# A change to a kernel

A Trainium2 kernel in raw Bass. Each change is traced through the code before it is run; then its result is given, and at the end why.

## The inputs

From the reference program:

~~~python
D_MODEL = 2048
BATCH = 1
SEQ = 256
DEPTH = 2
GRID_W = 64
N_MIXERS = 2
HEAD_DIM = 128
A_HEADS = 16
A_KV_HEADS = 4
ROPE_THETA = 10000.0
A_Q_BLOCK = 128
A_QKV_WIDTH = (A_HEADS + 2 * A_KV_HEADS) * HEAD_DIM
B_GROUPS = ((128, 1), (512, 4), (2048, 16))
B_HEADS_PER_GROUP = 8
B_Q_BLOCK = 64
B_WIDTH = len(B_GROUPS) * B_HEADS_PER_GROUP * HEAD_DIM
B_QKV_WIDTH = 3 * B_WIDTH
REL_BUCKETS = 32
REL_MAX_DISTANCE = 1024
D_FF = 5632
CONV_WIDTH = 3
EPS = 1e-6
NEG_INF = -1e30
N_A_LAYERS = (DEPTH + 1) // 2
N_B_LAYERS = DEPTH // 2
N_MIXERS_2 = 4
GROUP_WIDTH = D_MODEL // N_MIXERS_2
MIX_WIDTH = N_MIXERS_2 * GROUP_WIDTH
N_HEADS = GROUP_WIDTH // HEAD_DIM
Q_BLOCK = 128
RMS_EPS = 1e-6
NEG_INF_2 = -1e30
CMP_LEN = 32
CMP_STRIDE = 16
CMP_HIDDEN = HEAD_DIM
SEL_LEN = 64
SEL_TOPN = 16
WINDOW = 512
FORCED_BONUS = 1e6
MLA_Q_RANK = 384
MLA_KV_RANK = 128
MLA_NOPE = 128
MLA_ROPE = 64
MLA_V = 128
IN_WIDTH = sum(width for _, width in IN_SPLITS)
_drawn_inputs = setup_inputs
def setup_inputs(seed=0):
    out = dict(first_inputs(seed))
    for name, value in second_inputs(seed + 1).items():
        if name != "x":
            out[name + "_2"] = value
    return out
def setup_inputs(seed=0):
    import zlib
    import numpy as np
    out = dict(_drawn_inputs(seed))
    spreads = {}
    factors = {'a_q_gain': 8.0,
     'a_k_gain': 8.0,
     'mix_norm': 6.259,
     'conv_b': 3.063,
     'post_norm_g_2': 2.674,
     'nsa_cmp_pos_k_2': 55.004,
     'nsa_cmp_pos_v_2': 7.559,
     'mla_q_norm_g_2': 8.0,
     'mla_kv_norm_g_2': 8.0}
    for name, (base, spread) in spreads.items():
        noise = np.random.default_rng([zlib.crc32(name.encode()), seed]).standard_normal(out[name].shape)
        drawn = base * np.exp(spread * noise) if base else spread * noise
        out[name] = jnp.asarray(drawn.astype(out[name].dtype))
    for name, factor in factors.items():
        out[name] = (out[name] * factor).astype(out[name].dtype)
    return out
~~~

## The kernel

This version passes the check below. Parts that the changes do not touch are left out, as marked.

~~~python
from contextlib import ExitStack
import concourse.bass as bass
import numpy as np
from concourse import mybir
F32 = mybir.dt.float32
F32R = mybir.dt.float32r
ALU = mybir.AluOpType
ACT = mybir.ActivationFunctionType
AX_X = mybir.AxisListType.X
P = 128
TB = 2
S = TB * P
D = 2048
KT = D // P
FF = 5632
FFC = FF // P
# ... lines 17 to 19 left out
RAW = 4
SPLIT = 2
AHEAD = 2
A_HEADS, A_KV = 16, 4
B_HEADS, B_GROUPS = 8, 3
H2 = 4
N_CMP = (S - 32) // 16 + 1
SKEW = P * (2 * S + 1)
# ... lines 28 to 32 left out
def weight_units(w):
    units = []
    def rows(m, k0, nk, c0, nc_):
# ... lines 36 to 42 left out
    def ffn(layer):
        done = 0
        for part in FFN_PARTS:
            for j in range(part // 2):
                for half in range(2):
                    for k in (0, 8):
                        units.append(rows(w["w_up"][layer], k, 8, half * FF + (done + 2 * j) * P, 256))
            by_column_group(w["w_down"][layer], done, part, (512,) * 4)
            done += part
# ... lines 52 to 65 left out
    for layer in range(2):
        c0 = 0
        for _, width, cgs in PARTS:
# ... lines 69 to 74 left out
def make_core(nc, w, ctx):
    c = Core()
    c.nc, c.w = nc, w
    c.units = weight_units(w)
# ... lines 79 to 81 left out
    def sb(name, shape, dt=F32):
        return ctx.enter_context(nc.sbuf_tensor(name, shape, dt))
    c.bank = [ctx.enter_context(nc.psum_tensor(f"bank{i}", [P, 512], F32)) for i in range(8)]
    c.raw = [sb(f"raw{i}", [P, UNIT]) for i in range(RAW)]
    c.high = [sb(f"high{i}", [P, UNIT], F32R) for i in range(SPLIT)]
    c.low = [sb(f"low{i}", [P, UNIT], F32R) for i in range(SPLIT)]
# ... lines 88 to 93 stand in the diff
    c.causal = sb("causal", [P, TB, S])
    c.gain = sb("gain", [P, 6 * KT])
    c.eps = sb("eps", [P, 1])
    c.conv_all = sb("conv", [P, 2 * 4 * 2 * FFC])
    c.conv = [c.conv_all[:, i * 8 * FFC:(i + 1) * 8 * FFC].rearrange("p (a k) -> p a k", a=4) for i in range(2)]
    c.small = [sb(f"small{i}", [P, 68]) for i in range(2)]
    c.arrived = [ctx.enter_context(nc.semaphore(f"w_arrived{i}")) for i in range(RAW)]
    c.w_high = ctx.enter_context(nc.semaphore("w_high"))
    c.w_low = ctx.enter_context(nc.semaphore("w_low"))
# ... lines 103 to 108 stand in the diff
    if src is None:
        if u >= len(c.units):
            return
        src = c.units[u]
    k, n = src.shape[1], src.shape[2]
    if u >= RAW:
        sp.wait_ge(c.w_low, u - RAW + 1 + i * per)
    dst = c.raw[u % RAW][:, 0:k * n].rearrange("p (k n) -> p k n", k=k)
    sp.dma_start(dst, src).then_inc(c.arrived[u % RAW], 16)
def split_high(c, act, u, i=0, per=0):
    if u >= len(c.units):
        return
    act.wait_ge(c.arrived[u % RAW], 16 * (u // RAW + 1) + i * (per // RAW * 16))
    if u >= SPLIT:
        act.wait_ge(c.w_used, u - SPLIT + 1 + i * per)
    n = c.units[u].shape[1] * c.units[u].shape[2]
    act.activation(c.high[u % SPLIT][:, 0:n], c.raw[u % RAW][:, 0:n], ACT.Copy).then_inc(c.w_high, 1)
def split_low(c, dve, u, i=0, per=0):
    if u >= len(c.units):
        return
    dve.wait_ge(c.w_high, u + 1 + i * per)
    n = c.units[u].shape[1] * c.units[u].shape[2]
    dve.tensor_tensor(c.low[u % SPLIT][:, 0:n], c.raw[u % RAW][:, 0:n],
                      c.high[u % SPLIT][:, 0:n].bitcast(F32), ALU.subtract).then_inc(c.w_low, 1)
# ... lines 133 to 142 left out
class Chain:
    def __init__(self, eng, sem):
        self.eng, self.sem, self.n = eng, sem, 0
# ... lines 146 to 149 left out
def stage(c):
    st = ExitStack()
    c.stages += 1
    tag = f"st{c.stages}_"
    def sb(name, shape, dt=F32):
        return st.enter_context(c.nc.sbuf_tensor(tag + name, shape, dt))
    before, c.sems = c.sems, ExitStack()
# ... lines 157 to 161 left out
    def sem(name):
        sems.append(c.sems.enter_context(c.nc.semaphore(tag + name)))
        return sems[-1]
    st.callback(end)
    return st, sb, sem
def preload(c, sp, pairs):
    if pairs and c.n_preloads:
        sp.wait_ge(c.preloaded, 16 * c.n_preloads)
    for dst, src in pairs:
        sp.dma_start(dst, src).then_inc(c.preloaded, 16)
        c.n_preloads += 1
def await_preloads(c, eng):
    eng.wait_ge(c.preloaded, 16 * c.n_preloads)
def setup_stage(c, consts):
# ... lines 176 to 238 stand in the diff
        xn = sb("xn", [P, TB, D])
        stat = sb("stat", [P, 4, TB])
        squared, summed, inverted, rooted = sem("squared"), sem("summed"), sem("inverted"), sem("rooted")
        scaled = [sem(f"scaled{t}") for t in range(TB)]
        turned, high = sem("turned"), sem("high")
        block = st.enter_context(c.nc.Block())
        @block.sync
        def _(sp):
            preload(c, sp, ahead)
        @block.scalar
        def _(act):
# ... lines 250 to 255 left out
                act.activation(xn[:, 1, cols], c.x[:, 1, cols], ACT.Copy, scale=stat[:, 3, 1:2]).then_inc(scaled[1], 1)
            for b in range(8):
                act.wait_ge(turned, b + 1)
                for k in range(2):
# ... lines 260 to 265 stand in the diff
            chain.link(dve.tensor_tensor_reduce(xn[:, 1, :], c.x[:, 1, :], c.x[:, 1, :], 1.0, 0.0, ALU.mult,
                                                ALU.add, stat[:, 0, 1:2]))
            dve.wait_ge(squared, 1)
            chain.link(dve.tensor_scalar(stat[:, 1, :], stat[:, 0, :], 1.0 / D, EPS, ALU.mult, ALU.add))
# ... lines 270 to 274 left out
            for b in range(8):
                dve.wait_ge(high, b + 1)
                for k in range(2):
                    kt = 2 * b + k
# ... lines 279 to 284 stand in the diff
                if b % 4 == 0:
                    for t in range(TB):
                        pe.wait_ge(scaled[t], b // 4 + 1)
                for k in range(2):
                    for t in range(TB):
                        kt = 2 * b + k
                        ins = pe.transpose(c.bank[b][:, k * S + t * P:k * S + (t + 1) * P],
                                           xn[:, t, kt * P:(kt + 1) * P], c.ident[:, :])
                ins.then_inc(turned, 1)
# ... lines 294 to 297 left out
        ins = pe.transpose(bank[0:wd, at:at + n], piece, c.ident[0:n, 0:n])
        at += n
    return ins
def take_job(act, job, bank):
    pieces, dst, factor = job
    src = bank[0:pieces[0].shape[1], 0:sum(p.shape[0] for p in pieces)]
    if factor is None:
        return act.activation(dst, src, ACT.Silu)
    return act.activation(dst, src, ACT.Copy, scale=factor)
class Side:
    def __init__(self, wait=0, lag=2):
        self.wait, self.lag = wait, lag
        self.before, self.scalar, self.vector, self.jobs = None, {}, {}, {}
def token_product(c, lhs, n_groups, per_group, take, row=None, ahead=(), make_side=None):
    st, sb, sem = stage(c)
    u0 = c.u0
    n = n_groups * per_group
    with st:
        taken = sem("taken")
        row_loaded = sem("row_loaded") if row else None
        side = make_side(sb, sem, taken) if make_side else Side()
        own, turned, cleared = (sem(x) for x in ("own", "turned", "cleared")) if make_side else (None,) * 3
# ... lines 320 to 323 left out
        block = st.enter_context(c.nc.Block())
# ... lines 325 to 327 left out
        def take_group(dve, g):
# ... lines 329 to 331 left out
            for t in range(TB):
                take(dve, g, c.bank[2 * (g % 2) + t], t).then_inc(taken, 1)
        @block.sync
        def _(sp):
            if row:
                broadcast_row(sp, row[0], row[1], row_loaded)
            for j in range(n):
                load_unit(c, sp, u0 + j + RAW)
                if j == n // 4:
                    preload(c, sp, ahead)
        @block.scalar
        def _(act):
# ... lines 344 to 346 left out
            def take_jobs(group):
                for i, (g, job) in enumerate(jobs):
                    if g == group:
                        act.wait_ge(turned, i + 1)
# ... lines 351 to 362 left out
        def _(dve):
# ... lines 364 to 366 left out
            def side_work(g, i):
                if g in side.vector and 0 <= i < len(side.vector[g]):
                    if i == 0:
                        dve.wait_ge(taken, 2 * (g + 1))
# ... lines 371 to 383 left out
        def _(pe):
            def transposes(group):
                for i, (g, job) in enumerate(jobs):
                    if g == group:
                        pe.wait_ge(taken, 2 * (g + 1))
# ... lines 389 to 392 left out
                        transpose_job(c, pe, job, c.bank[4 + i % 4]).then_inc(turned, 1)
            for g in range(n_groups):
                if g >= 2:
                    pe.wait_ge(taken, 2 * (g - 1))
# ... lines 397 to 412 left out
def add_to_x(c):
    def take(dve, g, bank, t):
        cols = c.x[:, t, g * 512:(g + 1) * 512]
        return dve.tensor_tensor(cols, bank[:, :], cols, ALU.add)
    return take
def h_chunk(c):
# ... lines 419 to 425 stand in the diff
        cv = sb("cv", [P, 2, 4, S])
        sg = sb("sg", [P, 2, 2, S])
        centred, conv, silu, gated, rounded, lowered, own, taken = (sem(x) for x in (
            "centred", "conv", "silu", "gated", "rounded", "lowered", "own", "taken"))
        block = st.enter_context(c.nc.Block())
        parts = []
        u = c.u0
        for part in FFN_PARTS:
            parts.append((u, (0 if not parts else parts[-1][1] + parts[-1][2]), part // 2, 4 * len(parts)))
# ... lines 435 to 441 left out
        def _(sp):
            for u0, s0, slabs, _ in parts:
                for j in range(4):
                    load_unit(c, sp, u0 + j + RAW)
                with sp.Fori(0, slabs // 2 - 1) as i:
                    for j in range(4, 12):
                        load_unit(c, sp, u0 + j + RAW, i, 8, columns(i * 2 + (j // 4 + 1), (j % 4) // 2, (j % 2) * 8, s0))
                for j in range(4 * (slabs - 1), 6 * slabs):
                    load_unit(c, sp, u0 + j + RAW)
        @block.scalar
        def _(act):
            def centre(n0, s0, i=0):
                par = n0 % 2
                for q in range(4):
                    ch = (q // 2) * FFC + 2 * (s0 + n0) + q % 2
                    act.activation(cv[:, par, q, :], c.bank[2 * par + q // 2][:, (q % 2) * S:(q % 2 + 1) * S],
                                   ACT.Identity, bias=taps[:, 3, bass.ds(i * 2 + ch, 1)],
                                   scale=taps[:, 1, bass.ds(i * 2 + ch, 1)]).then_inc(centred, 1)
            def after(j, u0, s0, n0, i=0):
# ... lines 461 to 463 left out
                elif j == 2:
                    act.wait_ge(conv, s0 + n0 + 3 + i)
                    g = cv[:, n0 % 2, 0:2, :]
                    act.activation(g, g, ACT.Silu).then_inc(silu, 1)
                elif j == 3:
                    act.wait_ge(gated, s0 + n0 + 1 + i)
                    act.activation(c.yh[:, bass.ds(i * 2 + 2 * n0, 2), :], sg[:, n0 % 2, :, :], ACT.Copy).then_inc(rounded, 1)
            split_high(c, act, parts[0][0] + 1)
            for u0, s0, slabs, g0 in parts:
                for j in range(4):
                    split_high(c, act, u0 + j + AHEAD)
                with act.Fori(0, slabs - 2, 2) as i:
                    for s in (1, 2):
                        for j in range(4):
                            split_high(c, act, u0 + 4 * s + j + AHEAD, i, 4)
                            after(j, u0, s0, s - 1, i)
                for j in range(4):
                    split_high(c, act, u0 + 4 * (slabs - 1) + j + AHEAD)
                    after(j, u0, s0, slabs - 2)
                for j in range(2 * slabs):
# ... lines 484 to 489 stand in the diff
                par = n0 % 2
                if j == 1:
                    dve.wait_ge(centred, 4 * (s0 + n0 + 1) + i * 4)
                    for tap, src, dst in ((0, slice(0, S - 1), slice(1, S)), (2, slice(1, S), slice(0, S - 1))):
                        for q in range(4):
                            ch = (q // 2) * FFC + 2 * (s0 + n0) + q % 2
                            v = c.bank[2 * par + q // 2][:, (q % 2) * S:(q % 2 + 1) * S]
                            out = cv[:, par, q, dst]
                            if tap:
                                dve.wait_ge(own, 4 * (s0 + n0) + q + 1 + i * 4)
# ... lines 500 to 503 left out
                    ins.then_inc(conv, 1)
                elif j == 2:
                    dve.wait_ge(silu, s0 + n0 + 1 + i)
                    dve.tensor_tensor(sg[:, par, :, :], cv[:, par, 0:2, :], cv[:, par, 2:4, :], ALU.mult).then_inc(gated, 1)
                elif j == 3:
                    dve.wait_ge(rounded, s0 + n0 + 1 + i)
# ... lines 510 to 512 left out
            def take(u0, slabs, g):
                per = slabs // 2
                dve.wait_ge(c.w_used, u0 + 4 * slabs + (g + 1) * per)
                for t in range(TB):
                    cols = c.x[:, t, g * 512:(g + 1) * 512]
                    dve.tensor_tensor(cols, c.bank[4 + 2 * (g % 2) + t][:, :], cols, ALU.add).then_inc(taken, 1)
            last = None
            dve.sem_inc(conv, 2)
# ... lines 521 to 544 left out
        def _(pe):
            def slab(u0, s0, n0, i=0):
                par = n0 % 2
                pe.wait_ge(conv, s0 + n0 + 1 + i)
# ... lines 549 to 560 left out
            def down(u0, s0, slabs, g0):
                per = slabs // 2
                for g in range(4):
                    if g0 + g >= 2:
                        pe.wait_ge(taken, 2 * (g0 + g - 1))
                    for q in range(per):
                        u = u0 + 4 * slabs + g * per + q
                        pe.wait_ge(c.w_low, u + 1)
                        if g == 0:
                            pe.wait_ge(lowered, s0 + 2 * (q + 1))
# ... lines 571 to 586 left out
def turn_stage(c, jobs):
    st, sb, sem = stage(c)
    with st:
        turned, taken = sem("turned"), sem("taken")
        block = st.enter_context(c.nc.Block())
        @block.tensor
        def _(pe):
            for j, job in enumerate(jobs):
                if j >= 8:
                    pe.wait_ge(taken, j - 7)
                transpose_job(c, pe, job, c.bank[j % 8]).then_inc(turned, 1)
        @block.scalar
        def _(act):
            for j, job in enumerate(jobs):
                act.wait_ge(turned, j + 1)
# ... lines 602 to 608 stand in the diff
    nout = ns if joint else 1
    ahead = 1 if ns == 1 else 0
    with st:
        prob = sb("prob", [P, 2, ns, TB, S])
        prob_t = sb("prob_t", [P, 2, ns, TB, S])
        top = sb("top", [P, 2, ns, TB])
        neg = sb("neg", [P, 2, ns, TB])
        tot = sb("tot", [P, 2, ns, TB])
        rec = sb("rec", [P, 2, ns, TB])
# ... lines 618 to 624 stand in the diff
            return c.bank[3 + g % 2]
        def o_bank(n, s):
            return c.bank[5 + s] if joint else c.bank[5 + n % 2]
        @block.tensor
        def _(pe):
            def scores(n):
                for s, seg in enumerate(units[n]["segs"]):
# ... lines 632 to 640 left out
            def turns(n):
                for s, seg in enumerate(units[n]["segs"]):
                    g = n * ns + s
                    pe.wait_ge(weighted, g + 1)
                    if g >= 2:
                        pe.wait_ge(copied, g - 1)
# ... lines 647 to 652 left out
                    ins.then_inc(turned, 1)
            def values(n):
                for s, seg in enumerate(units[n]["segs"]):
                    pe.wait_ge(copied, n * ns + s + 1)
                    if s == 0 and n >= (1 if joint else 2):
                        pe.wait_ge(gated, (n if joint else n - 1) * nout)
                    k, blocks = min(seg["keys"], P), max(1, seg["keys"] // P)
                    for kb in range(blocks):
                        ins = pe.matmul(o_bank(n, s)[:, 0:S], seg["value"](kb), prob_t[0:k, n % 2, s, kb, :],
                                        start=kb == 0 and (joint or s == 0),
                                        stop=kb == blocks - 1 and (joint or s == ns - 1))
                    if joint or s == ns - 1:
                        ins.then_inc(valued, 1)
            if ahead:
                scores(0)
            for n in range(nu + 2):
                if n + ahead < nu:
                    scores(n + ahead)
                if n >= 2:
# ... lines 672 to 677 stand in the diff
            def maxima(n):
                b = n % 2
                if n >= 2:
                    dve.wait_ge(turned, (n - 1) * ns)
                for s, seg in enumerate(units[n]["segs"]):
                    g = n * ns + s
                    dve.wait_ge(scored, g + 1)
                    for qb in range(TB):
                        src = s_bank(g)[:, qb * S:qb * S + seg["keys"]]
                        dst = prob[:, b, s, qb, 0:seg["keys"]]
# ... lines 688 to 719 left out
            def output(n):
                for s in range(nout):
# ... lines 722 to 725 left out
                    src = o_bank(n, s)[:, 0:S]
                    if units[n]["gate"] is None:
                        dve.tensor_copy(out[:, s, :], src).then_inc(gated, 1)
                    else:
                        dve.tensor_tensor(out[:, s, :], src, units[n]["gate"], ALU.mult).then_inc(gated, 1)
            def low(n):
                for s in range(nout):
                    dve.wait_ge(rounded, n * nout + s + 1)
# ... lines 734 to 739 stand in the diff
                if 1 <= n <= nu:
                    weights(n - 1)
                if 3 <= n:
# ... lines 743 to 748 stand in the diff
                b = n % 2
                for s, seg in enumerate(units[n]["segs"]):
                    if joint and s == 0:
                        act.wait_ge(joined, n + 1)
                    elif not joint:
                        act.wait_ge(masked, n * ns + s + 1)
                    r = 0 if joint else s
# ... lines 756 to 760 left out
            def copies(n):
                for s, seg in enumerate(units[n]["segs"]):
# ... lines 763 to 765 left out
                    act.wait_ge(turned, g + 1)
                    k, w = min(seg["keys"], P), max(1, seg["keys"] // P) * S
                    act.activation(prob_t[0:k, n % 2, s, :, :].rearrange("p a q -> p (a q)")[:, 0:w],
                                   t_bank(g)[0:k, 0:w], ACT.Copy).then_inc(copied, 1)
            def high(n):
                for s in range(nout):
                    act.wait_ge(gated, n * nout + s + 1)
                    act.activation(c.yh[:, units[n]["out"][s], :], out[:, s, :], ACT.Copy).then_inc(rounded, 1)
            for n in range(nu + 2):
                if n < nu:
                    exps(n)
                if 1 <= n <= nu:
# ... lines 778 to 784 stand in the diff
        qkv = rb("qkv", [P, TB, nh * P + A_KV * P])
# ... lines 786 to 792 stand in the diff
        def pair(ap, i):
            return ap.rearrange("p (a b f) -> p a b f", a=2, b=2)[:, :, i, :]
        def make_side(sb, sem, taken):
            side = Side(wait=1, lag=5)
# ... lines 797 to 801 left out
            def tables(chain):
# ... lines 803 to 811 left out
            def rms(g):
                def work(act):
                    act.wait_ge(taken, 2 * (g + 1))
# ... lines 815 to 856 left out
            for g in range(nh // 4):
                side.scalar[g], side.vector[g] = rms(g), rotation(g)
                side.jobs[g] = [(head_pieces(qkv, 0, (h, h + 1)), both(qk_t[:, h:h + 2, :]),
                                 P ** -0.5 if h < A_HEADS else 1.0) for h in (4 * g, 4 * g + 2)]
            return side
        token_product(c, h_chunk(c), 6, 4, take, make_side=make_side)
        def unit(h):
            kv = A_HEADS + h // (A_HEADS // A_KV)
            return dict(segs=[dict(
# ... lines 866 to 903 stand in the diff
    slabs = 3 * B_GROUPS
    with st:
        taken, biased = sem("taken"), sem("biased")
# ... lines 907 to 913 stand in the diff
                    for t in range(TB):
                        src = bass.AP(scratch[1].tensor, row * SKEW + S - 1 - t * P, [[2 * S, P], [1, S]])
                        sp.dma_start(bias[:, i, g, t, :], src).then_inc(biased, 16)
            load_steps(c, sp, 2 * slabs)
            sp.wait_ge(biased, 16 * 2 * B_GROUPS * TB)
        @block.scalar
        def _(act):
            def take(m):
                act.wait_ge(c.w_used, u0 + 2 * (m + 1))
                g, kind = m // 3, m % 3
                bank = c.bank[m % 4][:, :]
                if kind < 2:
                    dst = (q_t, k_t)[kind][:, g, :, :].rearrange("p h q -> p (h q)")
                    act.activation(dst, bank, ACT.Copy, scale=P ** -0.5 if kind == 0 else 1.0).then_inc(taken, 1)
                else:
                    act.activation(v[:, :, g, :], bank.rearrange("p (t n) -> p t n", t=TB), ACT.Copy).then_inc(taken, 1)
            split_high(c, act, u0 + 1)
            for m in range(slabs):
                split_high(c, act, u0 + 2 * m + AHEAD)
                if m < slabs - 1:
                    split_high(c, act, u0 + 2 * m + 1 + AHEAD)
                take(m)
        @block.vector
        def _(dve):
            for j in range(-1, 2 * slabs - 1):
                split_low(c, dve, u0 + j + AHEAD)
        @block.tensor
        def _(pe):
            for m in range(slabs):
                if m >= 4:
                    pe.wait_ge(taken, m - 3)
# ... lines 945 to 959 left out
def mixer_b(c, consts, scratch):
    norm_stage(c, GAIN_MIX + KT)
    outer = ExitStack()
    with outer:
        def sb(name, shape):
            return outer.enter_context(c.nc.sbuf_tensor(name, shape, F32))
# ... lines 966 to 979 left out
def broadcast_row(sp, dst, row, sem):
    sp.dma_start(dst, row.unsqueeze(0).broadcast_to([P, row.shape[0]])).then_inc(sem, 16)
def final_norm_stage(c):
    st, sb, sem = stage(c)
    with st:
# ... lines 985 to 987 left out
        loaded, squared, inverted, rooted, own = (sem(x) for x in ("loaded", "squared", "inverted", "rooted", "own"))
        block = st.enter_context(c.nc.Block())
        @block.sync
        def _(sp):
            broadcast_row(sp, g[:, :], c.w["final_norm"], loaded)
        @block.scalar
        def _(act):
            for t in range(TB):
                act.activation(sq[:, t, :], c.x[:, t, :], ACT.Square, accum_out=stat[:, 0, t:t + 1]).then_inc(squared, 1)
            act.wait_ge(inverted, 1)
            act.activation(stat[:, 3, :], stat[:, 2, :], ACT.Sqrt).then_inc(rooted, 1)
        @block.vector
        def _(dve):
            chain = Chain(dve, own)
            dve.wait_ge(squared, 2)
            chain.link(dve.tensor_scalar(stat[:, 1, :], stat[:, 0, :], 1.0 / D, EPS, ALU.mult, ALU.add))
            dve.reciprocal(stat[:, 2, :], stat[:, 1, :]).then_inc(inverted, 1)
            dve.wait_ge(rooted, 1)
            dve.wait_ge(loaded, 16)
            for t in range(TB):
                dve.scalar_tensor_tensor(out=c.x[:, t, :], in0=c.x[:, t, :], scalar=stat[:, 3, t:t + 1], in1=g[:, :],
                                         op0=ALU.mult, op1=ALU.mult)
def project_part(c, layer, index, p, brow, jobs=(), ahead=(), work=None, lag=2):
# ... lines 1011 to 1013 left out
    def take(dve, g, bank, t):
        a, b = starts[g], starts[g] + groups[g]
        return dve.tensor_tensor(p[:, t, a:b], bank[:, 0:groups[g]], brow[:, a:b], ALU.add)
# ... lines 1017 to 1028 left out
    token_product(c, h_chunk(c), len(groups), 4, take, row=(brow[:, :], c.w["b_in_2"][layer, first:first + width]),
                  ahead=ahead, make_side=make_side)
# ... lines 1031 to 1044 left out
    st, sb, sem = stage(c)
# ... lines 1046 to 1050 left out
        (scored, sized, exped, logged, summed, powered, weighted, turned, copied, valued, gated, rounded, own) = (
            sem(x) for x in ("scored", "sized", "exped", "logged", "summed", "powered", "weighted", "turned",
                             "copied", "valued", "gated", "rounded", "own"))
        block = st.enter_context(c.nc.Block())
# ... lines 1055 to 1141 left out
def scoped(c, outer, tag):
    def sb(name, shape, dt=F32):
        return outer.enter_context(c.nc.sbuf_tensor(f"{tag}_{name}", shape, dt))
# ... lines 1145 to 1147 left out
        sb = scoped(c, outer, f"sb{layer}")
# ... lines 1149 to 1156 left out
def compress_stage(c, tok_t, small, comp, cmp_tab, w1k, w1v, w1v_rows, w2):
    st, sb, sem = stage(c)
    with st:
# ... lines 1160 to 1163 left out
        made, product, activated, first_half, rest, own = (sem(x) for x in (
            "made", "product", "activated", "first_half", "rest", "own"))
        block = st.enter_context(c.nc.Block())
        @block.sync
        def _(sp):
            sp.dma_start(w1v[:, :, :], w1v_rows[:, 0:16, :]).then_inc(first_half, 16)
            sp.wait_ge(product, 1)
            sp.dma_start(w1k[:, 0:16, :], w1v_rows[:, 16:32, :]).then_inc(rest, 16)
        @block.vector
        def _(dve):
            chain = Chain(dve, own)
            for i in range(2):
                base = tok_t[:, i, :]
                src = bass.AP(base.tensor, base.offset, [list(base.ap[0]), [1, 32], [16, N_CMP]])
# ... lines 1178 to 1204 left out
        def _(act):
            for i in range(2):
                act.wait_ge(product, i + 1)
                act.activation(hid[:, i, :], c.bank[i][:, 0:N_CMP], ACT.Silu).then_inc(activated, 1)
def rotate_stage(c, x3, tab, heads, width):
    st, sb, sem = stage(c)
# ... lines 1211 to 1213 left out
        block = st.enter_context(c.nc.Block())
        @block.vector
        def _(dve):
            chain = Chain(dve, own)
            for t in range(TB):
                rotate(chain, x3(t), tab, t, heads, width, part)
def mixer_nsa(c, layer, consts, small):
    with ExitStack() as outer:
        sb = scoped(c, outer, f"nsa{layer}")
# ... lines 1223 to 1254 left out
        with ExitStack() as inner:
            project_part(c, layer, 1, p, scoped(c, inner, f"nsa{layer}")("brow", [P, 1804]),
# ... lines 1257 to 1259 left out
                         ahead=[(tab[:, :, :, :], consts["rope"]), (cmask[:, :, :, :], consts["cmask"]),
# ... lines 1261 to 1275 left out
        attention(c, [dict(segs=[seg(h, b) for b in range(3)], gate=gate_t[:, h, :], out=[4 + h]) for h in range(H2)])
# ... lines 1277 to 1300 left out
def mixer_fox(c, layer, consts):
    with ExitStack() as outer:
        sb = scoped(c, outer, f"fox{layer}")
# ... lines 1304 to 1308 left out
        with ExitStack() as inner:
            project_part(c, layer, 2, p, scoped(c, inner, f"fox{layer}")("brow", [P, 2052]),
                         head_jobs(p, 0, H2, q_t, P ** -0.5) + head_jobs(p, 512, H2, k_t, 1.0)
                         + head_jobs(p, 1540, H2, gate_t, None), work=forget_work(c, p, fb, forget),
                         ahead=[(upper[:, :, :], consts["upper"]),
                                (fb[:, :], c.w["fox_forget_bias_2"][layer].unsqueeze(0).broadcast_to([P, H2]))])
        def unit(h):
            return dict(segs=[dict(
                keys=S, mask=c.causal, keep=None, weight=None,
                score=lambda qb: [(q_t[:, h, qb * P:(qb + 1) * P], k_t[:, h, :])]
                + [(forget[:, t, h, :], upper[:, t, :]) for t in range(TB)],
                value=lambda kb: p[:, kb, 1024 + h * P:1024 + (h + 1) * P])], gate=gate_t[:, h, :], out=[8 + h])
        attention(c, [unit(h) for h in range(H2)])
# ... lines 1322 to 1353 left out
def expand_stage(c, lat_t, q, kv, w_uq, w_ukv):
    st, sb, sem = stage(c)
    with st:
        product = sem("product")
        block = st.enter_context(c.nc.Block())
        @block.tensor
        def _(pe):
            await_preloads(c, pe)
            for t in range(TB):
                for half in range(2):
                    for k in range(3):
                        ins = pe.matmul(c.bank[4 * t + half][:, 0:384], lat_t[:, k, t * P:(t + 1) * P],
                                        w_uq[:, k, half * 384:(half + 1) * 384], start=k == 0, stop=k == 2)
                    ins.then_inc(product, 1)
                for half in range(2):
                    pe.matmul(c.bank[4 * t + 2 + half][:, :], lat_t[:, 3, t * P:(t + 1) * P],
                              w_ukv[:, half * 512:(half + 1) * 512], start=True, stop=True).then_inc(product, 1)
        @block.vector
        def _(dve):
            for t in range(TB):
                for half in range(2):
                    dve.wait_ge(product, 4 * t + half + 1)
                    dve.tensor_copy(q[:, t, half * 384:(half + 1) * 384], c.bank[4 * t + half][:, 0:384])
                for half in range(2):
                    dve.wait_ge(product, 4 * t + 2 + half + 1)
                    dve.tensor_copy(kv[:, t, half * 512:(half + 1) * 512], c.bank[4 * t + 2 + half][:, :])
def mixer_mla(c, layer, consts, small):
    with ExitStack() as outer:
        sb = scoped(c, outer, f"mla{layer}")
# ... lines 1383 to 1390 left out
        with ExitStack() as inner:
            project_part(c, layer, 3, p, scoped(c, inner, f"mla{layer}")("brow", [P, 1088]),
# ... lines 1393 to 1395 left out
                         ahead=[(tab[:, :, :, :], consts["rope64"]),
# ... lines 1397 to 1407 left out
        def unit(h):
            return dict(segs=[dict(
                keys=S, mask=c.causal, keep=None, weight=None,
                score=lambda qb: [(q_t[:, h, qb * P:(qb + 1) * P], k_t[:, h, :]),
                                  (qr_t[:, h, qb * P:(qb + 1) * P], kr_t[:, :])],
                value=lambda kb: kv[:, kb, h * 256 + P:(h + 1) * 256])], gate=gate_t[:, h, :], out=[12 + h])
        attention(c, [unit(h) for h in range(H2)])
def post_stage(c, layer, o):
    st, sb, sem = stage(c)
    with st:
# ... lines 1418 to 1420 left out
        loaded, squared, inverted, rooted, own = (sem(x) for x in ("loaded", "squared", "inverted", "rooted", "own"))
        block = st.enter_context(c.nc.Block())
        @block.sync
        def _(sp):
            broadcast_row(sp, g[:, :], c.w["post_norm_g_2"][layer], loaded)
        @block.scalar
        def _(act):
            for t in range(TB):
                if t:
                    act.wait_ge(squared, t)
                act.activation(sq[:, :], o[:, t, :], ACT.Square, accum_out=stat[:, 0, t:t + 1]).then_inc(squared, 1)
            act.wait_ge(inverted, 1)
            act.activation(stat[:, 3, :], stat[:, 2, :], ACT.Sqrt).then_inc(rooted, 1)
        @block.vector
        def _(dve):
# ... lines 1436 to 1440 left out
            dve.wait_ge(loaded, 16)
# ... lines 1442 to 1456 left out
def store_stage(c, out):
    st, sb, sem = stage(c)
    with st:
        stored = sem("stored")
        block = st.enter_context(c.nc.Block())
        @block.sync
        def _(sp):
            sp.dma_start(out[0].rearrange("(t p) d -> p t d", p=P), c.x[:, :, :]).then_inc(stored, 16)
            sp.wait_ge(stored, 16)
# ... lines 1466 to 1472 stand in the diff
            step()
        store_stage(c, out)
        c.sems.close()
def constants():
# ... lines 1477 to 1481 left out
    def tables(pos, half):
# ... lines 1483 to 1489 left out
    rows, cols = tables(t // 64, 32), tables(t % 64, 32)
    cmp_end = np.arange(N_CMP) * 16 + 31
    seen = cmp_end[None, :] <= q
    hot = np.zeros((33, B_GROUPS, 2 * S), f)
# ... lines 1494 to 1504 left out
        "causal": tiled(np.where(k <= q, 0.0, NEG)),
# ... lines 1506 to 1514 left out
def kernel(**inputs):
# ... lines 1516 to 1518 left out
    arrays, w, consts = {}, {}, {}
# ... lines 1520 to 1522 left out
    for name, a in constants().items():
        arrays[f"const_{name}"] = a
        consts[name] = nc.dram_tensor(f"const_{name}", a.shape, F32, kind="ExternalInput").ap()
    scratch = [nc.dram_tensor(name, shape, F32, kind="Internal").ap() for name, shape in (
# ... lines 1527 to 1531 left out
~~~

## The check

Each version is built for the chip and then run in the instruction-level simulator with its race detector on. The run must end, and the outputs must be finite and agree with the reference within bounds. A version can fail by a data race, a semaphore race, a deadlock, NaN or inf, wrong values, a read of memory that it has not written, or a refusal by the build. The simulator fills memory that was never written with NaN and refuses most reads of bytes that still belong to an earlier tile.

## Change 1, to the kernel above

~~~diff
--- before.py
+++ after.py
@@ -88,6 +88,7 @@
     c.x = sb("x", [P, TB, D])
     c.hh = sb("h_high", [P, KT, S], F32R)
     c.hl = sb("h_low", [P, KT, S], F32R)
+    c.spare = nc.alloc_sbuf_tensor_at("spare", [P, 2 * KT * S], F32, offset=nc.sbuf_base - 8 * KT * S)
     c.yh = sb("y_high", [P, KT, S], F32R)
     c.yl = sb("y_low", [P, KT, S], F32R)
     c.ident = sb("ident", [P, P])
@@ -103,6 +104,7 @@
     c.preloaded = ctx.enter_context(nc.semaphore("preloaded"))
     c.n_preloads = 0
     c.skewed = ctx.enter_context(nc.semaphore("bias_skewed"))
+    c.stored = ctx.enter_context(nc.semaphore("bias_stored"))
     c.w_used = ctx.enter_context(nc.semaphore("w_used"))
     return c
 def load_unit(c, sp, u, i=0, per=0, src=None):
@@ -176,63 +178,96 @@
     st, sb, sem = stage(c)
     with st:
         gain_rows = sb("gain_rows", [6 * KT, P])
-        conv_rows = sb("conv_rows", [2 * FFC, 2, 4, P])
-        small_rows = sb("small_rows", [68, 2, P])
-        x_loaded, g_loaded, s_loaded, c_loaded, turned = (sem(n) for n in (
-            "x_loaded", "gains_loaded", "small_loaded", "conv_loaded", "turned"))
+        x_loaded, g_loaded, turned = (sem(n) for n in ("x_loaded", "gains_loaded", "turned"))
         block = st.enter_context(c.nc.Block())
         @block.sync
         def _(sp):
+            sp.dma_start(c.x[:, :, :], c.w["x"][0].rearrange("(t p) d -> p t d", p=P)).then_inc(x_loaded, 16)
             sp.dma_start(c.ident[:, :], consts["ident"]).then_inc(g_loaded, 16)
             for name, at in (("mix_norm", GAIN_MIX), ("ffn_norm", GAIN_FFN), ("pre_norm_g_2", GAIN_PRE)):
                 sp.dma_start(gain_rows[at:at + 2 * KT, :],
                              c.w[name].rearrange("l (k p) -> (l k) p", p=P)).then_inc(g_loaded, 16)
-            sp.dma_start(c.x[:, :, :], c.w["x"][0].rearrange("(t p) d -> p t d", p=P)).then_inc(x_loaded, 16)
-            for u in range(2):
+            for u in range(RAW):
                 load_unit(c, sp, u)
-            for i in range(2):
-                sp.dma_start(small_rows[0:32, i, :], c.w["nsa_cmp_pos_k_2"][i]).then_inc(s_loaded, 16)
-                sp.dma_start(small_rows[32:64, i, :], c.w["nsa_cmp_pos_v_2"][i]).then_inc(s_loaded, 16)
-                sp.dma_start(small_rows[64:67, i, :], c.w["mla_q_norm_g_2"][i].rearrange("(k p) -> k p", p=P)).then_inc(s_loaded, 16)
-                sp.dma_start(small_rows[67:68, i, :], c.w["mla_kv_norm_g_2"][i:i + 1, :]).then_inc(s_loaded, 16)
-            for i in range(2):
-                for tap in range(3):
-                    sp.dma_start(conv_rows[:, i, tap, :],
-                                 c.w["conv_w"][i, tap].rearrange("(k p) -> k p", p=P)).then_inc(c_loaded, 16)
-                sp.dma_start(conv_rows[:, i, 3, :], c.w["conv_b"][i].rearrange("(k p) -> k p", p=P)).then_inc(c_loaded, 16)
-            sp.dma_start(c.causal[:, :, :], consts["causal"]).then_inc(x_loaded, 16)
-            for u in range(2, RAW):
-                load_unit(c, sp, u)
-            sp.wait_ge(x_loaded, 32)
-        @block.scalar
-        def _(act):
-            split_high(c, act, 0)
+            sp.wait_ge(x_loaded, 16)
         @block.vector
         def _(dve):
             dve.memset(c.eps[:, :], EPS)
-            split_low(c, dve, 0)
             dve.wait_ge(turned, 1)
             dve.tensor_copy(c.gain[:, :], c.bank[0][:, 0:6 * KT])
-            for i in range(2):
-                dve.wait_ge(turned, 2 + i)
-                dve.tensor_copy(c.small[i][:, :], c.bank[1 + i][:, 0:68])
-            for i in range(2):
-                dve.wait_ge(turned, 4 + i)
-                dve.tensor_copy(c.conv[i][:, :, :], c.bank[3 + i][:, 0:8 * FFC].rearrange("p (a k) -> p a k", a=4))
         @block.tensor
         def _(pe):
             pe.wait_ge(g_loaded, 64)
             pe.transpose(c.bank[0][:, 0:6 * KT], gain_rows[:, :], c.ident[0:6 * KT, 0:6 * KT]).then_inc(turned, 1)
-            pe.wait_ge(s_loaded, 128)
+class Tables:
+    STEPS = 6
+    def __init__(self, c, consts, scratch, sem):
+        self.c, self.consts, self.scratch = c, consts, scratch
+        self.small_rows = c.spare[0:68, 0:2 * P].rearrange("k (i p) -> k i p", i=2)
+        self.conv_rows = c.spare[0:2 * FFC, 256:256 + 8 * P].rearrange("k (i a p) -> k i a p", i=2, a=4)
+        self.table = c.spare[0:33, 1280:1280 + B_GROUPS * B_HEADS]
+        self.hot = c.spare[0:33, 1536:1536 + B_GROUPS * 2 * S].rearrange("r (g n) -> r g n", g=B_GROUPS)
+        self.rows = c.spare[0:B_HEADS, 3072:3072 + B_GROUPS * 2 * S].rearrange("h (g n) -> h g n", g=B_GROUPS)
+        self.loaded, self.filled, self.turned, self.taken = (
+            sem(n) for n in ("tables_loaded", "tables_filled", "tables_turned", "tables_taken"))
+    def load(self, sp):
+        c, n = self.c, 0
+        for i in range(2):
+            for dst, src in ((self.small_rows[0:32, i, :], c.w["nsa_cmp_pos_k_2"][i]),
+                             (self.small_rows[32:64, i, :], c.w["nsa_cmp_pos_v_2"][i]),
+                             (self.small_rows[64:67, i, :], c.w["mla_q_norm_g_2"][i].rearrange("(k p) -> k p", p=P)),
+                             (self.small_rows[67:68, i, :], c.w["mla_kv_norm_g_2"][i:i + 1, :]),
+                             (self.conv_rows[:, i, 3, :], c.w["conv_b"][i].rearrange("(k p) -> k p", p=P))):
+                sp.dma_start(dst, src).then_inc(self.loaded, 16)
+                n += 1
+            for tap in range(3):
+                sp.dma_start(self.conv_rows[:, i, tap, :],
+                             c.w["conv_w"][i, tap].rearrange("(k p) -> k p", p=P)).then_inc(self.loaded, 16)
+                n += 1
+        sp.dma_start(self.table[0:32, :], c.w["rel_bias"]).then_inc(self.loaded, 16)
+        sp.dma_start(self.hot, self.consts["b_hot"]).then_inc(self.loaded, 16)
+        sp.dma_start(c.causal[:, :, :], self.consts["causal"]).then_inc(self.loaded, 16)
+        self.n_loads = n + 3
+    def store(self, sp):
+        sp.wait_ge(self.taken, 9)
+        sp.dma_start(self.scratch[0].rearrange("(g h) n -> h g n", g=B_GROUPS), self.rows[:, :, :]).then_inc(self.c.stored, 16)
+        sp.wait_ge(self.c.stored, 16)
+    def turn(self, pe, k):
+        c, bank = self.c, self.c.bank[7]
+        if k == 0:
+            pe.wait_ge(self.loaded, 16 * self.n_loads)
             for i in range(2):
-                pe.transpose(c.bank[1 + i][:, 0:68], small_rows[:, i, :], c.ident[0:68, 0:68]).then_inc(turned, 1)
-            pe.wait_ge(c_loaded, 128)
+                ins = pe.transpose(bank[:, i * P:i * P + 68], self.small_rows[:, i, :], c.ident[0:68, 0:68])
+        elif k < 3:
+            pe.wait_ge(self.taken, 2 + 2 * (k - 1))
+            for a in range(4):
+                ins = pe.transpose(bank[:, a * 2 * FFC:(a + 1) * 2 * FFC], self.conv_rows[:, k - 1, a, :],
+                                   c.ident[0:2 * FFC, 0:2 * FFC])
+        else:
+            pe.wait_ge(self.filled, 1)
+            pe.wait_ge(self.taken, 6 + k - 3)
+            g = k - 3
+            ins = pe.matmul(bank[0:B_HEADS, :], self.table[:, g * B_HEADS:(g + 1) * B_HEADS], self.hot[:, g, :],
+                            start=True, stop=True)
+        ins.then_inc(self.turned, 1)
+    def fill(self, dve):
+        dve.memset(self.table[32:33, :], 1.0).then_inc(self.filled, 1)
+    def take(self, dve, k):
+        c, bank = self.c, self.c.bank[7]
+        dve.wait_ge(self.turned, k + 1)
+        if k == 0:
             for i in range(2):
-                for a in range(4):
-                    ins = pe.transpose(c.bank[3 + i][:, a * 2 * FFC:(a + 1) * 2 * FFC], conv_rows[:, i, a, :],
-                                       c.ident[0:2 * FFC, 0:2 * FFC])
-                ins.then_inc(turned, 1)
-def norm_stage(c, gain_col, ahead=()):
+                dve.tensor_copy(c.small[i][:, :], bank[:, i * P:i * P + 68]).then_inc(self.taken, 1)
+        elif k < 3:
+            dve.tensor_copy(c.conv[k - 1][:, :, :],
+                            bank[:, 0:8 * FFC].rearrange("p (a k) -> p a k", a=4)).then_inc(self.taken, 2)
+        else:
+            dve.tensor_copy(self.rows[:, k - 3, :], bank[0:B_HEADS, :]).then_inc(self.taken, 1)
+def skew_row(c, act, scratch, row):
+    act.wait_ge(c.stored, 16)
+    skewed = bass.AP(scratch[1].tensor, row * SKEW, [[2 * S + 1, P], [1, 2 * S]])
+    act.dma_start(skewed, scratch[0][row:row + 1, :].broadcast_to([P, 2 * S])).then_inc(c.skewed, 16)
+def norm_stage(c, gain_col, ahead=(), begin=False):
     st, sb, sem = stage(c)
     half = D // 2
     with st:
@@ -260,6 +295,8 @@
                     ins = act.activation(c.hh[:, 2 * b + k, :], c.bank[b][:, k * S:(k + 1) * S], ACT.Copy,
                                          scale=c.gain[:, gain_col + 2 * b + k:gain_col + 2 * b + k + 1])
                 ins.then_inc(high, 1)
+                if begin and b == 1:
+                    split_high(c, act, 0)
         @block.vector
         def _(dve):
             chain = Chain(dve, summed)
@@ -279,6 +316,8 @@
                     dve.scalar_tensor_tensor(out=c.hl[:, kt, :], in0=c.bank[b][:, k * S:(k + 1) * S],
                                              scalar=c.gain[:, gain_col + kt:gain_col + kt + 1],
                                              in1=c.hh[:, kt, :].bitcast(F32), op0=ALU.mult, op1=ALU.subtract)
+                if begin and b == 1:
+                    split_low(c, dve, 0)
         @block.tensor
         def _(pe):
             for b in range(8):
@@ -419,7 +458,7 @@
     return lambda k: (c.hh[:, k, :], c.hl[:, k, :])
 def y_chunk(c):
     return lambda k: (c.yh[:, k, :], c.yl[:, k, :])
-def ffn(c, layer):
+def ffn(c, layer, scratch=None):
     norm_stage(c, GAIN_FFN + layer * KT)
     st, sb, sem = stage(c)
     with st:
@@ -484,6 +523,11 @@
                     after(j + 1, u0, s0, slabs - 1)
                     if u0 + 4 * slabs + j + AHEAD <= end:
                         split_high(c, act, u0 + 4 * slabs + j + AHEAD)
+                    if scratch and s0 + j // 2 < B_GROUPS * B_HEADS and j % 2 == 0:
+                        skew_row(c, act, scratch, s0 + j // 2)
+            if scratch:
+                for row in range(sum(p[2] for p in parts), B_GROUPS * B_HEADS):
+                    skew_row(c, act, scratch, row)
         @block.vector
         def _(dve):
             def after(j, u0, s0, n0, i=0):
@@ -602,7 +646,7 @@
                 take_job(act, job, c.bank[j % 8]).then_inc(taken, 1)
 def head_pieces(p, t_cols, heads):
     return [p[:, t, t_cols + h * P:t_cols + (h + 1) * P] for h in heads for t in range(TB)]
-def attention(c, units, joint=False):
+def attention(c, units, joint=False, make_tables=None):
     st, sb, sem = stage(c)
     ns = len(units[0]["segs"])
     nu = len(units)
@@ -618,7 +662,14 @@
         out = sb("out", [P, nout, S])
         scored, masked, exped, weighted, turned, copied, valued, gated, rounded, lowered, joined, own = (sem(x) for x in (
             "scored", "masked", "exped", "weighted", "turned", "copied", "valued", "gated", "rounded", "lowered", "joined", "own"))
+        tables = make_tables(sem) if make_tables else None
+        first_table = nu - Tables.STEPS - 2
         block = st.enter_context(c.nc.Block())
+        if tables:
+            @block.sync
+            def _(sp):
+                tables.load(sp)
+                tables.store(sp)
         def s_bank(g):
             return c.bank[g % 3]
         def t_bank(g):
@@ -672,6 +723,8 @@
                     values(n - 2)
                 if 1 <= n <= nu:
                     turns(n - 1)
+                if tables and 0 <= n - first_table < Tables.STEPS:
+                    tables.turn(pe, n - first_table)
         @block.vector
         def _(dve):
             chain = Chain(dve, own)
@@ -734,6 +787,8 @@
                     kt = units[n]["out"][s]
                     dve.tensor_tensor(c.yl[:, kt, :], out[:, s, :], c.yh[:, kt, :].bitcast(F32),
                                       ALU.subtract).then_inc(lowered, 1)
+            if tables:
+                tables.fill(dve)
             for n in range(nu + 3):
                 if n < nu:
                     maxima(n)
@@ -743,6 +798,8 @@
                     low(n - 3)
                 if 2 <= n <= nu + 1:
                     output(n - 2)
+                if tables and 0 <= n - first_table < Tables.STEPS:
+                    tables.take(dve, n - first_table)
         @block.scalar
         def _(act):
             def exps(n):
@@ -778,7 +835,7 @@
                     copies(n - 1)
                 if n >= 2:
                     high(n - 2)
-def mixer_a(c, consts):
+def mixer_a(c, consts, scratch):
     nh = A_HEADS + A_KV
     with ExitStack() as outer:
         rb = scoped(c, outer, "a")
@@ -786,7 +843,7 @@
         tab = rb("rope_tab", [P, 2, TB, P])
         gains = rb("rope_gain", [P, 2, P])
         norm_stage(c, GAIN_MIX, ahead=[(tab[:, :, :, :], consts["a_rope"])] + [
-            (gains[:, i, :], c.w[name][0:1, :].broadcast_to([P, P])) for i, name in enumerate(("a_q_gain", "a_k_gain"))])
+            (gains[:, i, :], c.w[name][0:1, :].broadcast_to([P, P])) for i, name in enumerate(("a_q_gain", "a_k_gain"))], begin=True)
         qk_t = rb("qk_t", [P, nh, S])
         def take(dve, g, bank, t):
             return dve.tensor_copy(qkv[:, t, g * 512:(g + 1) * 512], bank[:, :])
@@ -866,38 +923,8 @@
                 keys=S, mask=None, keep=None, weight=None,
                 score=lambda qb: [(qk_t[:, h, qb * P:(qb + 1) * P], qk_t[:, kv, :])],
                 value=lambda kb: qkv[:, kb, (kv + A_KV) * P:(kv + A_KV + 1) * P])], gate=None, out=[h])
-        attention(c, [unit(h) for h in range(A_HEADS)])
+        attention(c, [unit(h) for h in range(A_HEADS)], make_tables=lambda sem: Tables(c, consts, scratch, sem))
     token_product(c, y_chunk(c), 4, 4, add_to_x(c))
-def bias_stage(c, consts, scratch):
-    st, sb, sem = stage(c)
-    with st:
-        table = sb("bucket_bias", [33, B_GROUPS * B_HEADS])
-        hot = sb("bucket_hot", [33, B_GROUPS, 2 * S])
-        rows = sb("bias_rows", [B_HEADS, B_GROUPS, 2 * S])
-        loaded, filled, product, copied, stored = (sem(x) for x in ("loaded", "filled", "product", "copied", "stored"))
-        block = st.enter_context(c.nc.Block())
-        @block.sync
-        def _(sp):
-            sp.dma_start(table[0:32, :], c.w["rel_bias"]).then_inc(loaded, 16)
-            sp.dma_start(hot[:, :, :], consts["b_hot"]).then_inc(loaded, 16)
-            sp.wait_ge(copied, 3)
-            sp.dma_start(scratch[0].rearrange("(g h) n -> h g n", g=B_GROUPS), rows[:, :, :]).then_inc(stored, 16)
-            sp.wait_ge(stored, 16)
-            skewed = bass.AP(scratch[1].tensor, 0, [[SKEW, B_GROUPS * B_HEADS], [2 * S + 1, P], [1, 2 * S]])
-            sp.dma_start(skewed, scratch[0].unsqueeze(1).broadcast_to([B_GROUPS * B_HEADS, P, 2 * S])).then_inc(c.skewed, 16)
-        @block.vector
-        def _(dve):
-            dve.memset(table[32:33, :], 1.0).then_inc(filled, 1)
-            for g in range(B_GROUPS):
-                dve.wait_ge(product, g + 1)
-                dve.tensor_copy(rows[:, g, :], c.bank[g][0:B_HEADS, :]).then_inc(copied, 1)
-        @block.tensor
-        def _(pe):
-            pe.wait_ge(loaded, 32)
-            pe.wait_ge(filled, 1)
-            for g in range(B_GROUPS):
-                pe.matmul(c.bank[g][0:B_HEADS, :], table[:, g * B_HEADS:(g + 1) * B_HEADS], hot[:, g, :],
-                          start=True, stop=True).then_inc(product, 1)
 def b_project(c, scratch, q_t, k_t, v, bias, first_head):
     st, sb, sem = stage(c)
     u0 = c.u0
@@ -907,7 +934,7 @@
         block = st.enter_context(c.nc.Block())
         @block.sync
         def _(sp):
-            sp.wait_ge(c.skewed, 16)
+            sp.wait_ge(c.skewed, 16 * B_GROUPS * B_HEADS)
             for i in range(2):
                 for g in range(B_GROUPS):
                     row = g * B_HEADS + first_head + i
@@ -1466,7 +1493,7 @@
 def build(nc, w, consts, scratch, out, upto=99):
     with ExitStack() as ctx:
         c = make_core(nc, w, ctx)
-        steps = [lambda: (setup_stage(c, consts), bias_stage(c, consts, scratch)), lambda: mixer_a(c, consts), lambda: ffn(c, 0),
+        steps = [lambda: setup_stage(c, consts), lambda: mixer_a(c, consts, scratch), lambda: ffn(c, 0, scratch),
                  lambda: mixer_b(c, consts, scratch), lambda: ffn(c, 1), lambda: final_norm_stage(c),
                  lambda: hybrid_layer(c, 0, consts), lambda: hybrid_layer(c, 1, consts)]
         for step in steps[:upto]:
~~~

### Trace

1. Hunks in order.
- `make_core`: `c.spare`, F32 [128, 8192], placed at `sbuf_base - 8*KT*S`; semaphore `c.stored`.
- `setup_stage`: small, conv and causal loads and the split of unit 0 leave. x, ident, gains and `RAW` units stay.
- `Tables`: 19 DMAs into `c.spare` and `c.causal`, six PE/DVE steps through bank 7, a store to `scratch[0]`. `skew_row`: one ACT DMA per row.
- `norm_stage`: `begin` splits unit 0 after b == 1.
- `ffn`: skew rows issued on ACT.
- `attention`: SP block, `turn`, `fill`, `take`.
- `mixer_a`: passes `begin=True` and `make_tables`.
- `bias_stage` removed; `b_project` waits for 384; `build` rewired.

2. Alias geometry. `hh` and `hl` each take KT*S*4 = 16*256*4 = 16384 bytes per partition, 32768 together. The offset goes back 8*16*256 = 32768, and `spare` is 2*16*256*4 = 32768 bytes. With `sbuf_base` as the current allocation end, it covers exactly `hh` and `hl`. Columns: small 0-255, conv 256-1279 (1024 = 2*4*128), table 1280-1303, hot 1536-3071, rows 3072-4607. They are disjoint and below 8192. Partition counts are 68, 88, 33, 33 and 8.

3. Does anything live in `hh` or `hl` while `spare` is used? The last reader is `token_product(c, h_chunk(c), ...)`, the stage before attention. Attention writes `c.yh` and `c.yl`. The following product uses `y_chunk(c)`. The next use of h is `norm_stage` in `ffn`, which rewrites all 16 slices of both tensors before any read. SP ends attention with `sp.wait_ge(self.c.stored, 16)`, so the DMA reading `rows` has landed first. The lifetimes do not cross.

4. Load count. Per i there are five pairs and three taps, 8 in all; two i give 16, plus table, hot and causal = 19. `self.n_loads = n + 3` = 19, so PE waits for 304, which is the full total. A shared semaphore is ambiguous only for partial counts; the Trainium skill's DMA page warns about a wait that a later DMA's early increments can fill, and no partial wait exists here. `n_loads` is set in the SP function, which stands before the tensor function.

5. Bank 7. With `joint=False`, scores use 0-2, turns 3-4, values 5-6 (`5 + n % 2`). Bank 7 is unused by attention. Step 0 writes columns 0-67 and 128-195; steps 1-2 write 4*88 = 352 columns; steps 3-5 write 512 on 8 partitions. Each is one bank or less. The PSUM page demands a guard between PE writes and DVE reads of a bank: `take` waits `turned >= k+1`, and `turn` waits on `taken`.

6. Values of `taken`. Step 0 adds 1+1 = 2; step 1 gives 4; step 2 gives 6; steps 3, 4, 5 give 7, 8, 9. Waits: k=1: 2; k=2: 4; k=3: 6; k=4: 7; k=5: 8; store: 9. Each wait equals the total after the previous step, and only DVE increments. `.then_inc(self.taken, 2)` on a compute instruction is unusual: the Trainium skill's overview says compute semaphores go by 1. Is it refused? A vector `dve.sem_inc(conv, 2)` stands in the passing code, but that is a different instruction, so legality of 2 on a copy is not established by a printed line. It remains a modest risk.

7. Does the interleaving deadlock? nu = 16, so `first_table` = 8 and n = 8..13; PE loops to 17 and DVE to 18. At n = 8 PE does scores(9), values(6), turns(7), turn 0. DVE does maxima(8), weights(7), low(5), output(6), take 0. turns(7) needs `weighted >= 8`, issued by weights(7) before take 0. values(6) needs copies(6), done by ACT at iteration 7. At n = 9 turn 1 needs take 0, at the end of DVE iteration 8, whose output(6) needs values(6), already issued. At n = 13 turn 5 needs take 4 from iteration 12, the same pattern. The loads have no waits ahead of them. No cycle appears.

8. Operands of steps 3-5: table [33, 8] is stationary, hot [33, 512] moving, both starting at partition 0. Row 32 is written by `fill`, waited through `filled`; rows 0-31 by DMA. The memset starts at partition 32, touching bytes that no DMA writes. `fill` starts after the h readers' stage, as step 3 shows.

9. Unit 0 split. Setup loads units 0-3, none waiting since u < RAW. ACT, after b == 1 in norm, waits `arrived[0] >= 16` and increments `w_high`; DVE waits `w_high >= 1` after its own b == 1. ACT's b == 1 needs `turned` from PE, which needs only `scaled`; it does not wait for DVE's low half. Unit 0 is split once, because only `mixer_a` passes `begin`, and before the product that reads it. All four `high` and `low` buffers are outside the h region.

10. Moved data. `c.conv` is first read by ffn 0, after attention. `c.small` and `c.causal` belong to the hybrid layers; `mixer_a` has `mask=None`. Setup still waits x at 16 (one DMA) and gains at 64 (four). Nothing reads the removed data earlier.

11. Skew rows. `slabs = part // 2`, and the parts total 44, so slabs total 22. For each part j even gives rows s0..s0+slabs-1, rows 0-21 overall; the tail loop gives 22 and 23. That is 24 DMAs = 384, matching `16 * B_GROUPS * B_HEADS`. The next ffn passes no scratch. Each DMA writes offset row*SKEW with steps 513 and 1, the same pattern as the removed one, now per row. The write end is 127*513+511 = 65662, below SKEW = 65664, so rows are disjoint.

12. Is a skipped element read? Each 513-element span leaves index 512. The reader has index 255 - 128t + s - p relative to 513p: t=0 gives 128..510, t=1 gives 0..382. Neither touches 512 nor goes negative.

13. Ordering in DRAM. The store reaches `stored` 16; ACT waits `c.stored >= 16` before each read of `scratch[0]`. SP in `b_project` waits the full 384 before reading `scratch[1]`. ACT is a permitted HWDGE issuer, and 128 short rows per DMA stay far below 65,535 descriptors per engine. The wait on `stored` is already met in ffn, so ACT is not held.

14. Weighing. The riskiest access is the reuse of h bytes through `spare`, closed by `sp.wait_ge(self.c.stored, 16)` and the full rewrite in ffn's norm. What remains is builder behaviour: the placed overlapping tensor and the increment of 2. No printed line shows a fault in order, count or value, so the forecast is that the version passes, with a build refusal as the main alternative.

Verdict before the run: it passes the check (chance of passing: 82 in 100).

### Result

The version passed the check. It also gave the right result on a Trainium2 chip.

## Why change 1 passed

A near version was refused by the build:

~~~text
AssertionError: ran out of SBUF while allocating tensor st3_part (dt.float32[128, 4, 128]); need 2048B, have 640B (base=228704, top=229344)
  line 920, in mixer_a: token_product(c, h_chunk(c), 6, 4, take, make_side=make_side)
  line 358, in token_product: side = make_side(sb, sem, taken) if make_side else Side()
  line 856, in make_side: part = sb("part", [P, 4, P])
  line 158, in sb: return st.enter_context(c.nc.sbuf_tensor(tag + name, shape, dt))
~~~

From that version to this one (the hunks that bear on the fault; 3 others are left out):

~~~diff
--- before.py
+++ after.py
@@ -88,6 +88,6 @@
     c.x = sb("x", [P, TB, D])
     c.hh = sb("h_high", [P, KT, S], F32R)
-    c.spare = nc.alloc_sbuf_tensor_at("spare", [P, KT * S], F32, offset=nc.sbuf_base - 4 * KT * S)
     c.hl = sb("h_low", [P, KT, S], F32R)
+    c.spare = nc.alloc_sbuf_tensor_at("spare", [P, 2 * KT * S], F32, offset=nc.sbuf_base - 8 * KT * S)
     c.yh = sb("y_high", [P, KT, S], F32R)
     c.yl = sb("y_low", [P, KT, S], F32R)
@@ -106,5 +106,4 @@
     c.skewed = ctx.enter_context(nc.semaphore("bias_skewed"))
     c.stored = ctx.enter_context(nc.semaphore("bias_stored"))
-    c.rows = sb("bias_by_head", [B_HEADS, B_GROUPS, 2 * S])
     c.w_used = ctx.enter_context(nc.semaphore("w_used"))
     return c
@@ -209,5 +208,5 @@
         self.table = c.spare[0:33, 1280:1280 + B_GROUPS * B_HEADS]
         self.hot = c.spare[0:33, 1536:1536 + B_GROUPS * 2 * S].rearrange("r (g n) -> r g n", g=B_GROUPS)
-        self.rows = c.rows
+        self.rows = c.spare[0:B_HEADS, 3072:3072 + B_GROUPS * 2 * S].rearrange("h (g n) -> h g n", g=B_GROUPS)
         self.loaded, self.filled, self.turned, self.taken = (
             sem(n) for n in ("tables_loaded", "tables_filled", "tables_turned", "tables_taken"))
@@ -233,5 +232,5 @@
         sp.wait_ge(self.taken, 9)
         sp.dma_start(self.scratch[0].rearrange("(g h) n -> h g n", g=B_GROUPS), self.rows[:, :, :]).then_inc(self.c.stored, 16)
-        sp.wait_ge(self.loaded, 16 * self.n_loads)
+        sp.wait_ge(self.c.stored, 16)
     def turn(self, pe, k):
         c, bank = self.c, self.c.bank[7]
~~~

The near version was refused because it gave one of the bias buffers, `c.rows`, memory of its own. The message shows how little is free. In the near version `part`, [128, 4, 128] F32 (2048 bytes), met 640 free bytes inside `mixer_a`.

That version held `c.rows = sb("bias_by_head", [B_HEADS, B_GROUPS, 2 * S])` for the whole kernel. It is 3 * 512 * 4 = 6144 bytes per partition, charged although it uses eight partitions. The shortfall was 1408 bytes. Without that tensor, 6784 bytes are free and 4736 remain after `part`.

The passing version puts `self.rows` in `c.spare[0:B_HEADS, 3072:...]`, columns 3072 to 4607. The near version's `spare` had 4096 columns over `hh` alone, so `2 * KT * S` over both `hh` and `hl` is needed. The alias adds no bytes.

The alias is sound because `h_chunk(c)` is read in the product before attention, and `norm_stage` in `ffn` rewrites h afterwards. SP ends attention with `sp.wait_ge(self.c.stored, 16)`, so the store has finished reading `rows` by then. The near run does not test that wait. The deciding rule, capacity per partition, comes from the message.

The trace in hindsight. The forecast was right. Steps 2 and 3 decided it: `spare` covers exactly `hh` and `hl`, and their contents are dead during attention. What is missing is capacity: the trace never says that the alias is what keeps `mixer_a` within SBUF, the one limit that the near version hit.

Step 11 rested on the left-out `FFN_PARTS` for its 44 and 22. Step 10's claim about who uses `c.small` and `c.causal` also rests partly on left-out lines. The build's acceptance settles both doubts of step 14: the placed overlapping tensor and `.then_inc(self.taken, 2)` on a copy. The right result on the chip shows that the increment of 2 worked there in this kernel.

To carry over. When a change moves a short-lived stage's buffers into a longer scope, charge their full free-dimension bytes against the tightest later stage, even for a tensor on eight partitions. If they are laid over dead tensors instead, check the alias's extent, the last reader before, the full rewrite after, and the wait that ends a DMA's read.
